# A change to a kernel

A Trainium2 kernel in raw Bass. Each change is traced through the code before it is run; then its result is given, and at the end why.

## The inputs

From the reference program:

~~~python
D_MODEL = 1024
BATCH = 1
SEQ = 512
DEPTH = 1
CHUNK = 64
N_META = 16
META_PAD = (CHUNK - N_META % CHUNK) % CHUNK
RMS_EPS = 1e-6
GLA_HEADS = 4
GLA_DK = D_MODEL // 8
GLA_DV = D_MODEL // 4
GLA_GATE_RANK = 16
GLA_GATE_NORM = 16.0
GLA_QK = GLA_HEADS * GLA_DK
GLA_VW = GLA_HEADS * GLA_DV
SSD_D_INNER = 2 * D_MODEL
SSD_HEADDIM = 64
SSD_HEADS = SSD_D_INNER // SSD_HEADDIM
SSD_GROUPS = 4
SSD_HPG = SSD_HEADS // SSD_GROUPS
SSD_STATE = 128
SSD_CONV = 4
SSD_BC = SSD_GROUPS * SSD_STATE
SSD_XBC = SSD_D_INNER + 2 * SSD_BC
PEER_HEADS = 8
PEER_N_KEYS = 128
PEER_N_EXPERTS = PEER_N_KEYS * PEER_N_KEYS
PEER_KEY_DIM = 256
PEER_HALF = PEER_KEY_DIM // 2
PEER_TOPK = 16
PEER_BLOCK = 256
IN_SPLITS = (GLA_QK, GLA_QK, GLA_VW, GLA_VW, GLA_GATE_RANK, SSD_D_INNER, SSD_XBC, SSD_HEADS, D_MODEL, D_MODEL)
IN_WIDTH = GLA_QK * 2 + GLA_VW * 2 + GLA_GATE_RANK + SSD_D_INNER + SSD_XBC + SSD_HEADS + 2 * D_MODEL
MIX_W = D_MODEL
HEAD_DIM = 64
ATTN_W = MIX_W // 2
def setup_inputs(seed=0):
    out = dict(first_inputs(seed))
    for name, value in second_inputs(seed + 1).items():
        if name != "x":
            out[name + "_2"] = value
    return out
def setup_inputs(seed=0):
    import zlib
    import numpy as np
    out = dict(_drawn_inputs(seed))
    spreads = {}
    factors = {'attn_sinks_2': 5.375,
     'mix_post_norm_2': 3.501,
     'ffn_pre_norm_2': 3.547,
     'conv_b_2': 6.953,
     'ffn_post_norm_2': 4.627}
    for name, (base, spread) in spreads.items():
        noise = np.random.default_rng([zlib.crc32(name.encode()), seed]).standard_normal(out[name].shape)
        drawn = base * np.exp(spread * noise) if base else spread * noise
        out[name] = __import__('jax').numpy.asarray(drawn.astype(out[name].dtype))
    for name, factor in factors.items():
        out[name] = (out[name] * factor).astype(out[name].dtype)
    return out
~~~

## The kernel

This version passes the check below. Parts that the changes do not touch are left out, as marked.

~~~python
from contextlib import ExitStack
import numpy as np
import concourse.bass as bass
from concourse import mybir
F32 = mybir.dt.float32
F32R = mybir.dt.float32r
U32 = mybir.dt.uint32
F16 = mybir.dt.float16
ALU = mybir.AluOpType
ACT = mybir.ActivationFunctionType
AX = mybir.AxisListType.X
P = 128
D = 1024
KD = D // P
SEQ = 512
META = 16
L = META + SEQ
NB = SEQ // P
# ... lines 19 to 44 left out
def constants():
# ... lines 46 to 75 left out
    arg = (np.arange(SEQ, dtype=f)[None, :] * angle[:, None]).astype(f)
# ... lines 77 to 79 left out
class Core:
    def __init__(self, nc, ctx):
        self.nc, self.ctx = nc, ctx
        self.banks = ctx.enter_context(nc.psum_tensor("banks", [P, 8, 512], F32))
# ... lines 84 to 95 left out
    def sems(self, phase, names):
        self.in_use += [self.nc.alloc_semaphore(name=f"{phase}_{n}") for n in names.split()]
        return self.in_use[-len(names.split()):]
# ... lines 99 to 127 left out
def load_phase(k, name, pairs):
    (loaded,) = k.sems(name, "loaded")
# ... lines 130 to 135 left out
def store_phase(k, name, to, source):
    (stored,) = k.sems(name, "stored")
    with k.nc.Block() as block:
        @block.sync
        def _(sp):
            sp.dma_start(to, source).then_inc(stored, 16)
            sp.wait_ge(stored, 16)
def norm_phase(k, name, src, dst, weight, groups, tiles, n, add=None):
# ... lines 144 to 146 left out
    squared, square_used, summed, root, recip, scaled = k.sems(name, "squared square_used summed root recip scaled")
    with ExitStack() as ctx:
# ... lines 149 to 154 left out
        with nc.Block() as block:
            @block.scalar
            def _(act):
                act.wait_ge(scaled, 1)
# ... lines 159 to 184 left out
            def _(dve):
                nc.vector.memset(eps[:], EPS).then_inc(scaled, 1)
                done = 1
                for g in range(groups):
                    dve.wait_ge(root, g + 1)
                    if g >= 2:
                        dve.wait_ge(scaled, done)
                    nc.vector.reciprocal(rstd[:, g % 2, :], std[:, g % 2, :]).then_inc(recip, 1)
                    dve.wait_ge(recip, g + 1)
                    for t in range(tiles):
                        m = g * tiles + t
                        if weight is None:
                            nc.vector.tensor_tensor(dst[:, m, :], src[:, m, :], rstd[:, g % 2, :],
                                                    ALU.mult).then_inc(scaled, 1)
                        else:
                            nc.vector.scalar_tensor_tensor(dst[:, m, :], src[:, m, :], weight[:, m:m + 1],
                                                           rstd[:, g % 2, :], ALU.mult, ALU.mult).then_inc(scaled, 1)
                        done += 1
                if add is not None:
                    for m in range(groups * tiles):
                        dve.wait_ge(scaled, 2 + m)
# ... lines 206 to 213 left out
def split_phase(k, name, src, pair, tiles):
    nc = k.nc
    high_done, low_done = k.sems(name, "high_done low_done")
# ... lines 217 to 227 left out
def product_phase(k, name, w_dram, x, kt, mt, n, finish, dst=None, other=None, at=0, source=None, silu_from=None,
# ... lines 229 to 236 left out
    product, psum_read, gate_out, written, high_done, low_done = k.sems(
        name, "product psum_read gate_out written high_done low_done")
    x_high, x_low, x_low_pool = k.sems(name, "x_high x_low x_low_pool") if source is not None else (None,) * 3
    w_in = k.sems(name, " ".join(f"w_in{r}" for r in range(raws)))
    gated = finish in ("times_silu", "times_gate", "gate_add")
    func = {"silu": ACT.Silu, "times_silu": ACT.Silu, "times_gate": ACT.Sigmoid, "gate_add": ACT.Sigmoid}.get(finish, ACT.Copy)
    with ExitStack() as ctx:
        def sb(nm, shape, dt=F32):
            return ctx.enter_context(nc.sbuf_tensor(f"{name}_{nm}", shape, dt))
# ... lines 246 to 262 left out
        with nc.Block() as block:
# ... lines 264 to 275 left out
            def _(pe):
# ... lines 277 to 283 left out
                with pe.Fori(0, mt // U) as g:
                    for r in range(U):
                        pe.wait_ge(low_done, g * U + (r + 1 + raws))
                        pe.wait_ge(psum_read, g * U + (r + 1))
                        for c in range(kt):
                            cols = slice(c * P, (c + 1) * P)
# ... lines 290 to 356 left out
def chunk_cols(c):
    return slice(0, META) if c == 0 else slice(META + (c - 1) * CH, META + c * CH)
def block_cols(b):
    return slice(META + b * P, META + (b + 1) * P)
def gla_phase(k, name, following, hn, low, gate_w, wq, wk, wv, o):
# ... lines 362 to 364 left out
    (q_done, k_done, v_done, gate_done, gate_abs, gate_exp, gate_ln, lg_done, g_done, g_last, e_done, to_last,
     prod, kdt_done, att_done, blocks_done, kdt_ready, v_ready, kv_done, state, att_copy, att_ready, o_done, o_out, head_gate, cleared,
     high_done, low_done, across_done, across_ready) = k.sems(
# ... lines 368 to 370 left out
    with ExitStack() as ctx:
        def sb(n, shape):
            return ctx.enter_context(nc.sbuf_tensor(f"{name}_{n}", shape, F32))
# ... lines 374 to 378 left out
        ab, abm, lg, lgm = sb("ab", [P, SEQ]), sb("abm", [META, P]), sb("lg", [P, SEQ]), sb("lgm", [META, P])
# ... lines 380 to 387 left out
        S = sb("S", [P, NB, GLA_DV])
# ... lines 389 to 392 left out
        tokens = slice(META, L)
        halves = (slice(0, CH), slice(CH, P))
# ... lines 395 to 400 left out
        def first_half(b):
            return slice(META + b * P, META + b * P + CH)
        def second_half(b):
            return slice(META + b * P + CH, META + (b + 1) * P)
# ... lines 405 to 408 left out
        with nc.Block() as block:
# ... lines 410 to 428 left out
            def _(pe):
# ... lines 430 to 471 left out
                def values(h):
# ... lines 473 to 476 left out
                    for b in range(NB + 1):
                        cols = block_cols(b) if b < NB else slice(0, P)
# ... lines 479 to 562 left out
            def _(dve):
# ... lines 564 to 582 left out
                for h in range(GLA_HEADS):
# ... lines 584 to 589 left out
                    nc.vector.tensor_copy(glast[:, 1:9], B[:, 6, CH - 1:SEQ:CH]).then_inc(g_last, 1)
# ... lines 591 to 637 left out
def ssd_phase(k, name, following, d, h, ln_mix, pre, hn, low, w_xbc, conv, skip, dt, bias, a_log, acum, e_acum, to_end, e_total, e_total_m, y, spare,
# ... lines 639 to 645 left out
    (high_done, low_done, cleared, product, tap, convolved, act_done, skipped, x_turned, x_used, b_turned, b_out, cb_done, row_in0, row_in1,
     diff, absd, seg, m_ready, kv_done, decayed, state, inter_scaled, y_done, y_tok, y_turned, y_out, z_out, z_gated) = k.sems(
        name, "high_done low_done cleared product tap convolved act_done skipped x_turned x_used b_turned b_out cb_done row_in0 row_in1 "
              "diff absd seg m_ready kv_done decayed state inter_scaled y_done y_tok y_turned y_out z_out z_gated")
    (weights_in, consts_in, others_in, w_scaled, small_done, small_out, dt_turned, squared, added, square_sum, root, recip, spread, r_out,
     dt_scaled, low_scaled, pre_high, pre_low, full_done, x_high, x_low, scaled, set_up, biased, abs_done, u_done, v, exps, neg, sums, summed,
     end_diff, e_diff, rows_out, rows_stored) = k.sems(
        name, "weights_in consts_in others_in w_scaled small_done small_out dt_turned squared added square_sum root recip spread r_out "
              "dt_scaled low_scaled pre_high pre_low full_done x_high x_low scaled set_up biased abs_done u_done v exps neg sums summed "
              "end_diff e_diff rows_out rows_stored")
    PIECES, SLOTS, SMALL = 4, 3, 2 * SSD_HEADS
    h_in = k.sems(name, " ".join(f"h_in{i}" for i in range(PIECES)))
    n, nx = (NB + 1) * SSD_HEADS, NB * SSD_HEADS
    with ExitStack() as ctx:
        def sb(n, shape):
            return ctx.enter_context(nc.sbuf_tensor(f"{name}_{n}", shape, F32))
# ... lines 662 to 668 left out
        S = sb("S", [P, 4, H * HD])
# ... lines 670 to 684 left out
        full, meta = slice(0, P), slice(0, META)
# ... lines 686 to 706 left out
        with nc.Block() as block:
# ... lines 708 to 807 left out
            def _(pe):
# ... lines 809 to 841 left out
                def sums_of_a():
                    pe.wait_ge(neg, 1)
                    pe.wait_ge(r_out, 1)
                    m = slice(nx, n)
# ... lines 846 to 943 left out
                def state_part(g, c):
                    b, half = (c - 1) // 2, (c - 1) % 2
                    rr = meta if c == 0 else slice(half * CH, half * CH + CH)
# ... lines 947 to 957 left out
                def within(g, b):
# ... lines 959 to 963 left out
                    for h in range(H):
                        for i in range(2):
                            rr = slice(i * CH, i * CH + CH)
# ... lines 967 to 1046 left out
            def _(act):
# ... lines 1048 to 1057 left out
                def first_tap(m):
                    if m < T:
                        act.wait_ge(scaled, m + 1)
# ... lines 1061 to 1191 left out
            def _(dve):
# ... lines 1193 to 1265 left out
                def scale(m):
                    dve.wait_ge(product, m + 1)
                    to = B[:, pair(m):pair(m) + 2, 0:264]
                    nc.vector.tensor_tensor(to, to, r_all.rearrange(two, h=2), ALU.mult).then_inc(scaled, 1)
# ... lines 1270 to 1420 left out
DENSE = SEQ - P
# ... lines 1422 to 1453 left out
def queries_phase(k, name, following, h, weight, w_q, pre, hb, q, normed, sq, total, turned, keys, keys_loaded, ranks, top, idx):
# ... lines 1455 to 1461 left out
    (eps_set, x_high, x_low, high_done, low_done, product, squared, added, square_sum, root, recip, spread, spread_out, evicted,
     scaled, hb_high, hb_low) = k.sems(
        name, "eps_set x_high x_low high_done low_done product squared added square_sum root recip spread spread_out evicted "
              "scaled hb_high hb_low")
    w_in = k.sems(name, " ".join(f"w_in{r}" for r in range(RING)))
    with ExitStack() as ctx:
        def sb(nm, shape, dt=F32):
            return ctx.enter_context(nc.sbuf_tensor(f"{name}_{nm}", shape, dt))
        raw, high, low = k.raw, k.high, k.low
        eps, std, by_token, r_all = sb("eps", [P, 1]), sb("std", [P, NB]), sb("by_token", [P, NB]), sb("r_all", [P, SEQ])
        with nc.Block() as block:
# ... lines 1473 to 1484 left out
            def _(pe):
# ... lines 1486 to 1519 left out
                pe.wait_ge(scaled, KD)
# ... lines 1521 to 1524 left out
            def _(act):
# ... lines 1526 to 1536 left out
                def normed_high(c):
                    act.wait_ge(scaled, c + 1)
# ... lines 1539 to 1565 left out
            def _(dve):
# ... lines 1567 to 1605 left out
                for m in range(4, TILES + 2):
# ... lines 1607 to 1620 left out
                    if 4 <= m < 4 + KD:
                        c = m - 4
                        nc.vector.scalar_tensor_tensor(normed[:, c, :], h[:, c, :], weight[:, c:c + 1], r_all[:], ALU.mult, ALU.mult
                                                       ).then_inc(scaled, 1)
# ... lines 1625 to 1627 left out
                    if 6 <= m < 6 + KD:
                        c = m - 6
                        dve.wait_ge(hb_high, c + 1)
                        dve.wait_ge(scaled, c + 1)
# ... lines 1632 to 1640 left out
def begin_load_phase(k, name, pairs):
    (begun,) = k.sems(name, "begun")
# ... lines 1643 to 1657 left out
def experts_phase(k, name, following, q, out, keys, hb, u, v, u_rows, by_token, gathered, early, w_dram, ws, es, ranks, tops, idxs, norm_weight, norm_gain):
# ... lines 1659 to 1669 left out
    (passed, exp_need, exp_done, turned, chosen_out, hot_equal, hot_done, spread_done, copied,
     u_high, u_low, u_low_tail, u_done, gelu, v_high, v_low, v_done, a_full, a_high, a_low,
     row_index, tables, spread_tables, dotted, dot_gelu, row_weight, v_used, block_done, out_act, out_dve) = k.sems(
# ... lines 1673 to 1675 left out
    rows_in = k.sems(name, " ".join(f"rows_in{r}" for r in range(ROW_SLOTS)))
    vrows_in = k.sems(name, " ".join(f"vrows_in{r}" for r in range(ROW_SLOTS_V)))
    raw_in, es_in = (k.sems(name, " ".join(f"{n}_in{r}" for r in range(RING))) for n in ("raw", "es"))
    ws_in = k.sems(name, " ".join(f"ws_in{r}" for r in range(RING // 2)))
    a_stored = k.sems(name, "a_stored0 a_stored1")
    (w_stored,) = k.sems(name, "w_stored")
    with ExitStack() as ctx:
        def sb(n, shape, dt=F32):
            return ctx.enter_context(nc.sbuf_tensor(f"{name}_{n}", shape, dt))
# ... lines 1685 to 1718 left out
        def dense_of(b):
            return slice((b - 1) * P, b * P)
# ... lines 1721 to 1725 left out
        with nc.Block() as program:
            @program.sync
            def _(sp):
                def store_part(half, part):
                    if part == 0:
                        sp.wait_ge(copied, (half + 1) * GROUPS)
                    r = slice(part * KEYS_PART, (part + 1) * KEYS_PART)
# ... lines 1733 to 1768 left out
            def _(pe):
# ... lines 1770 to 1776 left out
                def spread(n):
# ... lines 1778 to 1781 left out
                    for i in range(PER):
                        of_token = slice(i * P, (i + 1) * P)
# ... lines 1784 to 1798 left out
                for t in range(TILES):
# ... lines 1800 to 1804 left out
                    for c in range(KD):
                        last = product3(nc, B[:, t % 2, 0:DENSE], [a[:, c * P:(c + 1) * P] for a in u_places[t % 3]],
                                        [a[:, c, P:SEQ] for a in hb], c == 0, c == KD - 1)
# ... lines 1808 to 1821 left out
                def down(t, first, end):
                    for b in range(BLOCKS):
                        for part in range(2):
# ... lines 1825 to 1827 left out
                            last = product3(nc, B[:, bank, :], [a[:, t % 2, b * P:(b + 1) * P] for a in (ah, al)],
                                            [a[:, t % 2, part * SEQ:(part + 1) * SEQ] for a in (high, low)], first, end)
# ... lines 1830 to 1862 left out
            def _(act):
# ... lines 1864 to 1889 left out
                def choose(b):
                    act.wait_ge(turned, b)
                    groups_of = slice((b - 1) * P // PER, b * P // PER)
# ... lines 1893 to 1904 left out
                scores_copy(slice(0, 1), 1)
                scores_copy(slice(1, NB), 2)
# ... lines 1907 to 1945 left out
                for b in range(BLOCKS):
                    act.wait_ge(block_done, b + 1)
                    nc.scalar.activation(sums[:, b, 0:SEQ], B[:, SUM_BANKS[b][0], :], ACT.Copy).then_inc(out_act, 1)
# ... lines 1949 to 1987 left out
            def _(dve):
# ... lines 1989 to 2205 left out
                for b in range(BLOCKS):
                    dve.wait_ge(block_done, b + 1)
                    nc.vector.tensor_copy(sums[:, b, SEQ:2 * SEQ], B[:, SUM_BANKS[b][1], :]).then_inc(out_dve, 1)
                dve.wait_ge(k.ahead_high, k.split_ahead + 2)
                nc.vector.tensor_tensor(low[:, 1, :], raw[:, 1, :], high[:, 1, :].bitcast(F32), ALU.subtract).then_inc(k.ahead_low, 1)
def ssd_out_phase(k, name, first_head, w_z, w_up, w_gb, x, y, pair, norm_weight, mixed):
# ... lines 2212 to 2215 left out
    (product, psum_read, psum_added, high_done, low_done, silu_done, gated, squared, added, square_sum, root, recip, scaled,
     x_high, x_low, gate_done, eps_set, mixed_sum) = k.sems(
        name, "product psum_read psum_added high_done low_done silu_done gated squared added square_sum root recip scaled "
              "x_high x_low gate_done eps_set mixed_sum")
    w_in = k.sems(name, " ".join(f"w_in{r}" for r in range(RING)))
# ... lines 2221 to 2232 left out
    with ExitStack() as ctx:
        def sb(nm, shape, dt=F32):
            return ctx.enter_context(nc.sbuf_tensor(f"{name}_{nm}", shape, dt))
        raw, high, low = k.raw, k.high, k.low
        silu, sq, std = sb("silu", [P, 2, SEQ]), sb("sq", [P, 4, SEQ]), sb("std", [P, SEQ])
        eps = sb("eps", [P, 1])
        with nc.Block() as block:
# ... lines 2240 to 2278 left out
            def _(act):
# ... lines 2280 to 2306 left out
                def root_of(g):
                    act.wait_ge(square_sum, g + 1)
                    act.wait_ge(eps_set, 1)
                    if g >= 1:
                        act.wait_ge(scaled, 4 * g)
                    nc.scalar.activation(std[:], B[:, BUF + g % 2, :], ACT.Sqrt, bias=eps[:, 0:1], scale=1.0 / (4 * P)
                                         ).then_inc(root, 1)
                def pair_high(t):
                    act.wait_ge(scaled, t + 1)
# ... lines 2316 to 2332 left out
            def _(dve):
# ... lines 2334 to 2354 left out
                def scale(t):
                    dve.wait_ge(recip, t // 4 + 1)
                    dve.wait_ge(gated, t + 1)
                    nc.vector.scalar_tensor_tensor(y[:, t, :], y[:, t, :], norm_weight[:, t:t + 1], std[:], ALU.mult, ALU.mult
                                                   ).then_inc(scaled, 1)
# ... lines 2360 to 2388 left out
def gla_out_phase(k, name, following, w_gout, w_up, w_ga, w_out, x, o, pair, norm_weight, mixed, h):
# ... lines 2390 to 2393 left out
    (product, psum_read, psum_added, high_done, low_done, gated, squared, added, square_sum, root, recip, scaled,
     x_high, x_low, gate_out, mixed_sum, eps_set) = k.sems(
        name, "product psum_read psum_added high_done low_done gated squared added square_sum root recip scaled "
              "x_high x_low gate_out mixed_sum eps_set")
    w_in = k.sems(name, " ".join(f"w_in{r}" for r in range(RING)))
    sources = [w[m] for w in (w_gout, w_up, w_ga, w_out) for m in range(KD)]
    PAIR_AT = {5: (0, 1), 6: (2, 3), 7: (4,), 8: (5,), 9: (6, 7)}
    with ExitStack() as ctx:
        def sb(nm, shape, dt=F32):
            return ctx.enter_context(nc.sbuf_tensor(f"{name}_{nm}", shape, dt))
        raw, high, low = k.raw, k.high, k.low
        gates, sq, std = sb("gates", [P, 2, SEQ]), sb("sq", [P, KD, SEQ]), sb("std", [P, GLA_HEADS, SEQ])
        eps = sb("eps", [P, 1])
        with nc.Block() as block:
# ... lines 2408 to 2440 left out
            def _(act):
# ... lines 2442 to 2468 left out
                def pair_high(c):
                    act.wait_ge(gated, c + 1)
                    act.wait_ge(scaled, c + 1)
# ... lines 2472 to 2503 left out
            def _(dve):
# ... lines 2505 to 2518 left out
                def scale(t):
                    dve.wait_ge(recip, t // 2 + 1)
                    dve.wait_ge(gated, min(t + 1, KD))
                    nc.vector.scalar_tensor_tensor(o[:, t, :], o[:, t, :], norm_weight[:, t:t + 1], std[:, t // 2, :], ALU.mult,
                                                   ALU.mult).then_inc(scaled, 1)
# ... lines 2524 to 2575 left out
def att_parts_of(spare_weights):
    return [a[:].rearrange("p r (c n) -> p (r c) n", n=SEQ) for a in spare_weights]
# ... lines 2578 to 2583 left out
def second_mixer_phase(k, name, source, following, h, first_norm, gain, second_norm, pair, spare_weights, qkg, key, value, loads, sinks, out, x3):
# ... lines 2585 to 2605 left out
    (gains, own_copied, own_turned, summed, x_high, x_low, high_done, low_done, product, squared, added, plain_squared, plain_added,
     square_sum, root, recip, spread, spread_out, evicted, scaled, silu_done, values_out, value_block, loaded) = k.sems(
        name, "gains own_copied own_turned summed x_high x_low high_done low_done product squared added plain_squared plain_added "
              "square_sum root recip spread spread_out evicted scaled silu_done values_out value_block loaded")
    w_in = k.sems(name, " ".join(f"w_in{r}" for r in range(RING)))
    (scored, masked, max_done, exp_done, inv, normed, turned, turned_out, o_done, o_out) = k.sems(
        name, "scored masked max_done exp_done inv normed turned turned_out o_done o_out")
    (rotated, cosd, sind, pair_done, outer, inner_done, att_ready, kz_turned, kz_copied, kv_done, state, ro_done, ro_out,
     mean_done, centred, r_squared, var_done, var_out, r_root, r_inv, r_normed, final, r_spread) = k.sems(
# ... lines 2615 to 2625 left out
    def block(b):
        return slice(b * P, (b + 1) * P)
    blocks = "p (b n) -> p b n"
    with ExitStack() as ctx:
        def sb(nm, shape, dt=F32):
            return ctx.enter_context(nc.sbuf_tensor(f"{name}_{nm}", shape, dt))
# ... lines 2632 to 2635 left out
        sq, total = sb("sq", [P, SLOTS, SEQ]), sb("total", [P, 2, SEQ])
        eps, both = sb("eps", [P, 2]), sb("both", [P, KD])
# ... lines 2638 to 2644 left out
        qx, kz, S, r_both = out[:, 4, :], out[:, 5, :], out[:, 6, :].rearrange("p (b n) -> p b n", b=NB), out[:, 7, :]
        tc, ts = sq[:, 0:2, :], sq[:, 2:4, :]
        qp, kp = total[:, 0, :], total[:, 1, :]
        cent, o, r_sq, att, kzt = x3[:, 0:4, :], x3[:, 4, :], x3[:, 5, :], x3[:, 6, :], x3[:, 7, :]
# ... lines 2649 to 2652 left out
        with nc.Block() as program:
# ... lines 2654 to 2668 left out
            def _(pe):
# ... lines 2670 to 2734 left out
                def scores(g):
# ... lines 2736 to 2742 left out
                    for kv in range(KV_HEADS):
                        r = slice(kv * A_HD, kv * A_HD + A_HD)
# ... lines 2745 to 2785 left out
                def ret_inner(t):
                    if t == 0:
                        pe.wait_ge(scaled, KD)
# ... lines 2789 to 3031 left out
            def _(dve):
# ... lines 3033 to 3057 left out
                def scale(c):
                    if c == 0:
                        dve.wait_ge(spread_out, 2)
                    nc.vector.scalar_tensor_tensor(h[:, c, :], h[:, c, :], first_norm[:, c:c + 1], o, ALU.mult, ALU.mult
                                                   ).then_inc(scaled, 1)
# ... lines 3063 to 3182 left out
def mixer_out_phase(k, name, following, w_out, mix, pair, att_pair, post_norm, x3, spread_bank):
# ... lines 3184 to 3186 left out
    (eps_set, x_high, x_low, high_done, low_done, product, copied, squared, added, square_sum, root, recip, spread) = k.sems(
        name, "eps_set x_high x_low high_done low_done product copied squared added square_sum root recip spread")
    w_in = k.sems(name, " ".join(f"w_in{r}" for r in range(RING)))
    with ExitStack() as ctx:
        def sb(nm, shape, dt=F32):
            return ctx.enter_context(nc.sbuf_tensor(f"{name}_{nm}", shape, dt))
        raw, high, low = k.raw, k.high, k.low
        sq, total = sb("sq", [P, SLOTS, SEQ]), sb("total", [P, SEQ])
        eps, std, by_token = sb("eps", [P, 1]), sb("std", [P, NB]), sb("by_token", [P, NB])
        with nc.Block() as block:
# ... lines 3197 to 3229 left out
            def _(act):
# ... lines 3231 to 3241 left out
                def copy(m):
                    nc.scalar.activation(x3[:, m, :], B[:, m % BUF, :], ACT.Copy, scale=post_norm[:, m:m + 1]).then_inc(copied, 1)
# ... lines 3244 to 3263 left out
                        act.wait_ge(product, KD - 1)
                        k.split_high(act)
                    evict(m - 2)
                act.wait_ge(k.ahead_in[1], 16 * (k.loaded_ahead + 1))
                nc.scalar.activation(high[:, 1, :], raw[:, 1, :], ACT.Copy).then_inc(high_done, 1)
                act.wait_ge(eps_set, 1)
                act.wait_ge(square_sum, 1)
                nc.scalar.activation(std[:], B[:, BUF, 0:NB], ACT.Sqrt, bias=eps[:, 0:1], scale=1.0 / D).then_inc(root, 1)
            @block.vector
            def _(dve):
                def weight_low(m):
                    if m < 2:
                        dve.sem_inc(low_done, 1)
                        return
                    dve.wait_ge(high_done, m + 1)
                    nc.vector.tensor_tensor(low[:, m % 2, :], raw[:, m % RING, :], high[:, m % 2, :].bitcast(F32), ALU.subtract
                                            ).then_inc(low_done, 1)
                nc.vector.memset(eps[:], EPS).then_inc(eps_set, 1)
                weight_low(0)
                weight_low(1)
                for c in range(ATT_CHUNKS, KD):
                    if c == KD - 1:
                        dve.wait_ge(x_high, 1)
                    nc.vector.tensor_tensor(pair[1][:, c, :], mix[:, c, :], pair[0][:, c, :].bitcast(F32), ALU.subtract
                                            ).then_inc(x_low, 1)
                for m in range(2, KD + 2):
                    if m < KD:
                        weight_low(m)
                    if m == KD + 1:
                        k.split_low(dve)
                    if m >= 3:
                        dve.wait_ge(squared, m - 1)
                        if m >= 4:
                            dve.wait_ge(added, m - 3)
                        nc.vector.tensor_tensor(total[:], total[:], sq[:, (m - 2) % SLOTS, :], ALU.add).then_inc(added, 1)
                dve.wait_ge(root, 1)
                nc.vector.reciprocal(by_token[:], std[:]).then_inc(recip, 1)
                dve.wait_ge(high_done, KD + 1)
                nc.vector.tensor_tensor(low[:, 1, :], raw[:, 1, :], high[:, 1, :].bitcast(F32), ALU.subtract).then_inc(low_done, 1)
def feed_forward_phase(k, name, x2, x3, post_bank, pre_norm, out_norm, pair, w_up, taps, y, w_down, out):
    nc = k.nc
    B = k.banks
# ... lines 3306 to 3311 stand in the diff
    DOWN_END = [max(s for s, (t, _) in enumerate(DOWN) if t == m) + 1 for m in range(KD)]
    TAPS_AT = [min(t + LAG, UP + (t - UP + 4) // 2) for t in range(UP - 1)] + [UP + 2]
    GELU_AT = [min(2 * f + LAG + 1, UP + f - FT + 2) for f in range(FT)]
# ... lines 3315 to 3324 stand in the diff
    sources = [w_up[m] for m in range(UP)] + [w_down[m, :, j * KD * P:j * KD * P + width(UP + s)] for s, (m, j) in enumerate(DOWN)]
    with ExitStack() as ctx:
        def sb(nm, shape, dt=F32):
            return ctx.enter_context(nc.sbuf_tensor(f"{name}_{nm}", shape, dt))
        raw, high, low = k.raw, k.high, k.low
        conv, ge = sb("conv", [P, RING, SEQ]), sb("ge", [P, 2, SEQ])
# ... lines 3331 to 3336 stand in the diff
            return (range(NB), range(0, NB // 2), range(NB // 2, NB))[i]
        def half(i):
            return slice(i * HALF, (i + 1) * HALF)
        def weight(a, m):
            return (high, low)[a][:, m % 2, :] if m < WEIGHTS - 1 else pair[a][:].rearrange("p c n -> p (c n)")[:, 0:KD * P]
        def down_bank(m):
            return B[:, BUF + m % 3, :]
        with nc.Block() as block:
            @block.sync
            def _(sp):
                for m in range(RING, WEIGHTS):
                    sp.wait_ge(low_done, m - RING + 1)
                    sp.dma_start(raw[:, m % RING, 0:width(m)], sources[m]).then_inc(w_in[m % RING], 16)
                for i in range(2):
                    for c in range(0, KD, 2):
                        sp.wait_ge(out_ready_pool, i * KD // 2 + c // 2 + 1)
                        sp.wait_ge(out_ready, i * KD // 2 + c // 2 + 1)
                        sp.dma_start(out[:, c:c + 2, half(i)], x2[:, c:c + 2, half(i)]).then_inc(stored, 16)
                sp.wait_ge(stored, 16 * KD)
            @block.tensor
            def _(pe):
                def square_sums(i, bank):
                    for b in blocks_of(i):
                        last = nc.tensor.matmul(bank[:, b:b + 1], total[:, b * P:(b + 1) * P], k.const("ones")[:, 0:1],
                                                start=True, stop=True)
                    last.then_inc(square_sum, 1)
                def spread_root(i, bank):
                    pe.wait_ge(recip, i + 1)
                    for b in blocks_of(i):
                        last = nc.tensor.matmul(bank[:, b * P:(b + 1) * P], by_token[:, i, b:b + 1].to_broadcast([P, P]),
                                                k.const("ident"), start=True, stop=True)
                    last.then_inc(spread, 1)
                def up_chunk(m, c):
                    last = product3(nc, B[:, m % BUF, :], [a[:, m % 2, c * P:(c + 1) * P] for a in (high, low)],
                                    [a[:, c, :] for a in pair], c == 0, c == KD - 1)
                    if c == KD - 1:
                        last.then_inc(product, 1)
                keep_running(k, 0, 7)
                pe.wait_ge(low_done, 1)
                for c in range(KD):
                    pe.wait_ge(x_low, c + 1)
                    up_chunk(0, c)
                    if c == BEHIND:
# ... lines 3380 to 3424 left out
                spread_root(2, B[:, 3, :])
            @block.scalar
            def _(act):
                def weight_high(m):
                    if m < 2:
                        act.sem_inc(high_done, 1)
                        return
                    if m < RING:
                        k.wait_ahead(act, m)
                    else:
                        act.wait_ge(w_in[m % RING], 16 * (m // RING))
                    if 2 <= m < WEIGHTS - 1:
                        act.wait_ge(product, m - 1)
                    nc.scalar.activation(weight(0, m)[:, 0:width(m)], raw[:, m % RING, 0:width(m)], ACT.Copy).then_inc(high_done, 1)
                def root_of(i, bank):
                    act.wait_ge(square_sum, i + 1)
                    at = slice(blocks_of(i)[0], blocks_of(i)[-1] + 1)
                    nc.scalar.activation(std[:, i, at], bank[:, at], ACT.Sqrt, bias=eps[:, 0:1], scale=1.0 / D).then_inc(root, 1)
                def gelu_part(f):
                    act.wait_ge(tap, 3 * (2 * f) + 3)
                    if f >= 2:
                        act.wait_ge(y_full, f - 1)
                    nc.scalar.activation(ge[:, f % 2, :], conv[:, 2 * f % RING, :], ACT.Gelu_apprx_tanh).then_inc(gelu, 1)
                def high_part(f):
                    act.wait_ge(y_full, f + 1)
                    nc.scalar.activation(y[0][:, f, :], conv[:, (2 * f + 1) % RING, :], ACT.Copy).then_inc(y_high, 1)
                def evict(m):
                    act.wait_ge(product, UP + DOWN_END[m])
                    if m == 0:
                        act.wait_ge(y_low, FT)
                    if m > SLOTS:
                        act.wait_ge(out_added, m - SLOTS)
                    nc.scalar.activation(x2[:, m, :], down_bank(m), ACT.Copy, scale=out_norm[:, m:m + 1]).then_inc(copied, 1)
                    nc.scalar.activation(total if m == 0 else conv[:, m % SLOTS, :], down_bank(m), ACT.Square).then_inc(out_squared, 1)
                def square(c):
                    if c > 5:
                        act.wait_ge(added, c - 5)
                    nc.scalar.activation(square_slot(c), x3[:, c, :], ACT.Square).then_inc(squared, 1)
                def evict_half(i):
                    act.wait_ge(product, UP + CHUNKS * LAST + 1 + i)
                    act.wait_ge(out_added, LAST - SLOTS)
                    nc.scalar.activation(conv[:, LAST % SLOTS, half(i)], B[:, 6 + i, 0:HALF], ACT.Square).then_inc(out_squared, 1)
                    nc.scalar.activation(x2[:, LAST, half(i)], B[:, 6 + i, 0:HALF], ACT.Copy, scale=out_norm[:, LAST:LAST + 1]
# ... lines 3468 to 3475 stand in the diff
                weight_high(2)
                square(KD - 2)
                square(KD - 1)
                weight_high(3)
                act.wait_ge(eps_set, 1)
                root_of(0, B[:, 5, :])
                weight_high(4)
                for m in range(5, WEIGHTS + 2):
                    if m < WEIGHTS:
                        weight_high(m)
                    if m in GELU_AT:
                        gelu_part(GELU_AT.index(m))
                    if m in Y_AT:
                        high_part(Y_AT.index(m))
                    if m == UP + DOWN_END[0]:
                        evict(0)
                    if m >= UP + 2 * CHUNKS + 1 and (m - UP - 1) % CHUNKS == 0 and m < WEIGHTS:
                        evict((m - UP - 1) // CHUNKS - 1)
                evict_half(0)
                root_of(1, B[:, 0, :])
                evict_half(1)
                root_of(2, B[:, 2, :])
            @block.vector
            def _(dve):
                def weight_low(m):
                    if m < 2:
                        dve.sem_inc(low_done, 1)
                        return
                    dve.wait_ge(high_done, m + 1)
                    nc.vector.tensor_tensor(weight(1, m)[:, 0:width(m)], raw[:, m % RING, 0:width(m)],
                                            weight(0, m)[:, 0:width(m)].bitcast(F32), ALU.subtract).then_inc(low_done, 1)
                def x_low_part(c):
                    dve.wait_ge(x_high, c + 1)
                    nc.vector.scalar_tensor_tensor(pair[1][:, c, :], x3[:, c, :], pre_norm[:, c:c + 1],
                                                   pair[0][:, c, :].bitcast(F32), ALU.mult, ALU.subtract).then_inc(x_low, 1)
                def add_square(c):
                    dve.wait_ge(squared, c + 1)
                    if c > 1:
# ... lines 3514 to 3520 stand in the diff
                    nc.vector.tensor_tensor(a, B[:, m % BUF, :], r_all, ALU.mult).then_inc(taken, 1)
                    if m % 2 == 0 and m >= RING:
                        dve.wait_ge(gelu, (m - RING) // 2 + 1)
                    if m % 2 == 1 and m >= RING:
                        dve.wait_ge(y_low, (m - RING) // 2 + 1)
                    dve.wait_ge(taken, m + 1)
                    nc.vector.tensor_scalar(to, a, taps[:, m, 2:3], taps[:, m, 3:4], ALU.mult, ALU.add).then_inc(tap, 1)
                    for s in (1, 2):
                        dve.wait_ge(tap, 3 * m + s)
                        nc.vector.scalar_tensor_tensor(to[:, s:SEQ], a[:, 0:SEQ - s], taps[:, m, 2 - s:3 - s], to[:, s:SEQ],
                                                       ALU.mult, ALU.add).then_inc(tap, 1)
                    if m % 2 == 1:
                        dve.wait_ge(gelu, m // 2 + 1)
                        dve.wait_ge(tap, 3 * m + 3)
                        nc.vector.tensor_tensor(to, ge[:, m // 2 % 2, :], to, ALU.mult).then_inc(y_full, 1)
                def low_part(f):
                    dve.wait_ge(y_high, f + 1)
                    nc.vector.tensor_tensor(y[1][:, f, :], conv[:, (2 * f + 1) % RING, :], y[0][:, f, :].bitcast(F32), ALU.subtract
                                            ).then_inc(y_low, 1)
                def add_last(i):
                    dve.wait_ge(out_squared, LAST + 1 + i)
                    dve.wait_ge(out_added, LAST - 1)
                    nc.vector.tensor_tensor(total[:, half(i)], total[:, half(i)], conv[:, LAST % SLOTS, half(i)], ALU.add
                                            ).then_inc(out_added, 1)
                def add_rest(i, c):
                    dve.wait_ge(out_scaled, i * KD + c + 1)
                    nc.vector.tensor_tensor(x2[:, c, half(i)], x2[:, c, half(i)], x3[:, c, half(i)], ALU.add).then_inc(out_ready, 1)
                nc.vector.memset(eps[:], EPS).then_inc(eps_set, 1)
                weight_low(0)
# ... lines 3550 to 3556 stand in the diff
                assemble(1)
                scale(2)
                for c in range(KD):
                    x_low_part(c)
                    if c + 3 < KD:
                        scale(c + 3)
                    if c + 2 < KD:
                        assemble(c + 2)
                weight_low(2)
                for c in range(1, KD):
                    add_square(c)
                weight_low(3)
                dve.wait_ge(root, 1)
                nc.vector.reciprocal(by_token[:, 0, :], std[:, 0, :]).then_inc(recip, 1)
# ... lines 3571 to 3576 stand in the diff
                    if 4 < m < WEIGHTS:
                        weight_low(m)
                    for t in range(UP):
                        if TAPS_AT[t] == m:
                            taps_of(t)
                    if m in Y_AT:
                        low_part(Y_AT.index(m))
                    if m >= UP + 2 * CHUNKS + 1 and (m - UP - 1) % CHUNKS == 0 and m < WEIGHTS:
                        t = (m - UP - 1) // CHUNKS - 1
                        dve.wait_ge(out_squared, t + 1)
                        if t > 1:
                            dve.wait_ge(out_added, t - 1)
                        nc.vector.tensor_tensor(total, total, conv[:, t % SLOTS, :], ALU.add).then_inc(out_added, 1)
                add_last(0)
                for i in range(2):
                    dve.wait_ge(root, 2 + i)
                    at = slice(i * NB // 2, (i + 1) * NB // 2)
                    nc.vector.reciprocal(by_token[:, 1 + i, at], std[:, 1 + i, at]).then_inc(recip, 1)
                    dve.wait_ge(spread, 2 + i)
                    dve.wait_ge(copied, KD + i)
                    for c in range(KD):
                        nc.vector.tensor_tensor(x2[:, c, half(i)], x2[:, c, half(i)], B[:, 1 + 2 * i, half(i)], ALU.mult
                                                ).then_inc(out_scaled, 1)
                        if c >= 2 and c % 2 == 0:
                            add_rest(i, c - 1)
                        if i == 0 and c == KD - 2:
                            add_last(1)
# ... lines 3604 to 3609 stand in the diff
                        nc.gpsimd.tensor_tensor(x2[:, c, half(i)], x2[:, c, half(i)], x3[:, c, half(i)], ALU.add
                                                ).then_inc(out_ready_pool, 1)
def tiled(w, width=P):
    kk, m = w.shape
    return np.ascontiguousarray(w.reshape(kk // P, P, m // width, width).transpose(2, 1, 0, 3)).reshape(m // width, P, -1)
def rows(w):
    return np.ascontiguousarray(w.reshape(-1, P, w.shape[1]).transpose(1, 0, 2))
def column(v):
    return np.ascontiguousarray(v.reshape(-1, P).T)
def layout(a):
    i = {}
    h0 = np.concatenate([a["meta_tokens"], a["x"][0]], 0)
    i["h0"] = rows(np.ascontiguousarray(h0.T))
    i["consts"], i["consts2"] = constants()
    w = a["w_in"][0]
    cut = np.cumsum([512, 512, 1024, 1024, 16, 2048, 3072, 32, 1024, 1024])
    q, kk, v, g_out, low, z, xbc, dt, ga, gb = np.split(w, cut[:-1], axis=1)
    i["wq"], i["wk"], i["wv"] = tiled(q), tiled(kk), tiled(v, GLA_DV)
    i["w_gout"], i["w_z"], i["w_ga"], i["w_gb"] = tiled(g_out), tiled(z), tiled(ga), tiled(gb)
    i["w_small"] = rows(np.concatenate([low, np.zeros_like(low), dt], 1))
    i["gate_w"] = np.concatenate([a["gla_w_gate2"][0], a["gla_b_gate"]], 0)
    c0 = SSD_GROUPS * 512
    group = [np.concatenate([c0 + np.arange(g * P, (g + 1) * P), c0 + 512 + np.arange(g * P, (g + 1) * P),
                             np.arange(g * 512, (g + 1) * 512)]) for g in range(SSD_GROUPS)]
    order = np.concatenate(group)
    i["w_xbc"] = tiled(xbc[:, order])
    taps = np.concatenate([a["ssd_conv_w"][0], a["ssd_conv_b"]], 0)[:, order]
    i["conv"] = np.ascontiguousarray(taps.reshape(5, SSD_GROUPS, 6, P).transpose(3, 1, 2, 0))
    every = lambda v: np.ascontiguousarray(np.broadcast_to(v, (P, v.shape[-1])))
    i["dt_bias"], i["a_log"] = every(a["ssd_dt_bias"]), every(a["ssd_a_log"])
    i["skip"] = column(np.repeat(a["ssd_d"][0], SSD_HD))
    i["ssd_norm"] = column(a["ssd_norm_w"][0])
    i["w_up_gla"], i["w_up_ssd"], i["w_out"] = tiled(a["w_up_gla"][0]), tiled(a["w_up_ssd"][0]), tiled(a["w_out"][0])
    i["ln_ffn"], i["ln_final"] = column(a["ln_ffn_w"][0]), column(a["ln_final_w"])
    i["w_q"] = tiled(a["peer_w_q"][0])
    i["keys"] = np.ascontiguousarray(a["peer_sub_keys"][0].reshape(2 * PEER_HEADS, KEYS, P).transpose(2, 0, 1))
    i["u"], i["v"], i["u_rows"] = tiled(a["peer_u"][0].T), a["peer_v"][0], a["peer_u"][0]
    w2 = a["w_in_2"][0]
    qa, ka, va, qr, kr, vr, gr = np.split(w2, np.cumsum([512, 128, 128, 512, 512, 512]), axis=1)
    pairs = np.concatenate([np.concatenate([np.arange(t * 64, t * 64 + 64), np.arange((t + 4) * 64, (t + 4) * 64 + 64)])
                            for t in range(4)])
    i["w_qkg2"] = tiled(np.concatenate([qa[:, pairs], qr, kr, gr], 1))
    i["w_kv2"] = rows(np.concatenate([ka, va, vr], 1))
# ... lines 3653 to 3656 left out
    both = np.concatenate([np.concatenate([np.arange(f * P, f * P + P), D_FF + np.arange(f * P, f * P + P)]) for f in range(FT)])
# ... lines 3658 to 3665 left out
def first_mixer(k, d, h, ln_ffn, ln_final, mix_pre):
    nc = k.nc
    with ExitStack() as ctx:
        def sb(n, shape):
            return ctx.enter_context(nc.sbuf_tensor(n, shape, F32))
# ... lines 3671 to 3675 left out
        with ExitStack() as scan:
# ... lines 3677 to 3696 left out
            y_pair = pair_of(nc, scan, "y", KD, SEQ)
# ... lines 3698 to 3705 left out
        pair = pair_of(nc, ctx, "mixer", KD, SEQ)
# ... lines 3707 to 3711 left out
def first_experts(k, d, hx, ln_ffn, ln_final):
    nc = k.nc
    with ExitStack() as ctx:
        def sb(n, shape):
            return ctx.enter_context(nc.sbuf_tensor(n, shape, F32))
        sb("gap_ahead_of_hb", [P, 72])
        hb = pair_of(nc, ctx, "hb", KD, SEQ)
        early = nc.dram_tensor("early_experts", (KEYS, P, DENSE), F32, kind="Internal").ap()
        w_dram = nc.dram_tensor("expert_weights", (KEYS // 2, KEYS, STORED // HALF, 2, HALF), F32, kind="Internal").ap()
        shared = sb("shared", [P, 2 * PEER_HEADS * SEQ + KEYS * HALF])
        q_end, q_block = 2 * PEER_HEADS * SEQ, 2 * PEER_HEADS * P
        n0 = q_end + 2 * PEER_HEADS * KEYS
        normed = shared[:, n0:n0 + KD * SEQ].rearrange("p (c n) -> p c n", n=SEQ)
        sq = shared[:, n0 + KD * SEQ:n0 + (KD + 4) * SEQ].rearrange("p (c n) -> p c n", n=SEQ)
# ... lines 3726 to 3735 left out
        ranks = k.sems("routing", "scored scores_out steps")
        tops = [sb(f"top{i}", [P, 2 * PEER_HEADS, TOPK]) for i in range(2)]
        idxs = [ctx.enter_context(nc.sbuf_tensor(f"idx{i}", [P, 2 * PEER_HEADS, TOPK], U32)) for i in range(2)]
        with ExitStack() as inner:
            pre = pair_of(nc, inner, "pre", KD, SEQ)
            k.loaded_ahead, k.split_ahead = k.loaded_ahead + 1, k.split_ahead + 1
            queries_phase(k, "pq", d["u"], hx, ln_ffn, d["w_q"], pre, hb, q, normed, sq, rows_ring[:, 0, 0:SEQ], by_token, keys, keys_loaded, ranks, tops, idxs)
# ... lines 3743 to 3746 left out
def second_block(k, d, x2, ln_final, final_gain, mix_pre, out):
    nc = k.nc
    with ExitStack() as ctx:
        def sb(n, shape):
            return ctx.enter_context(nc.sbuf_tensor(n, shape, F32))
        x3 = sb("x3", [P, KD, SEQ])
        norms = [sb(f"norm{i}", [P, KD]) for i in range(3)]
        taps = sb("taps", [P, 2 * FT, 4])
        with ExitStack() as inner:
# ... lines 3756 to 3759 left out
            pair = pair_of(nc, inner, "mixer2", KD, SEQ)
            mix = sb2("mix2", [P, KD, SEQ])
            spare_weights = [inner.enter_context(nc.sbuf_tensor(f"spare_{n}", [P, 2, KD * P], F32R)) for n in ("high", "low")]
            qkg = sb2("qkg", [P, 16, SEQ])
            key, value = sb2("key", [P, SEQ]), sb2("value", [P, NB, 5 * P])
# ... lines 3765 to 3768 left out
            second_mixer_phase(k, "mixers", lambda m: mixer_source(d["w_qkg2"], d["w_kv2"], m), d["w_out2"], x2, ln_final, final_gain, mix_pre, pair, spare_weights, qkg, key, value, loads, sinks,
                               mix, x3)
            k.free_stale()
            k.loaded_ahead, k.split_ahead = k.loaded_ahead + 1, k.split_ahead + 1
            mixer_out_phase(k, "out2", d["w_up2"], d["w_out2"], mix, pair, att_parts_of(spare_weights), norms[0], x3,
                            k.banks[:, 7, :])
        y_pair = pair_of(nc, ctx, "y_ff", FT, SEQ)
        pair = pair_of(nc, ctx, "ffn", KD, SEQ)
        k.loaded_ahead, k.split_ahead = k.loaded_ahead + 1, k.split_ahead + 1
        feed_forward_phase(k, "ff", x2, x3, k.banks[:, 7, :], norms[1], norms[2], pair, d["w_up2"], taps, y_pair, d["w_down2"],
                           out)
def program(nc, d, out):
    with ExitStack() as ctx:
# ... lines 3782 to 3785 left out
        x2 = h[:, :, META:L]
        first_experts(k, d, x2, ln_ffn, ln_final)
        second_block(k, d, x2, ln_final, ln_ffn, mix_pre, out)
def kernel(**inputs):
# ... lines 3790 to 3794 left out
    out = nc.dram_tensor("out_dram", (P, KD, SEQ), F32, kind="ExternalOutput").ap()
# ... lines 3796 to 3798 left out
    return np.ascontiguousarray(y.transpose(2, 1, 0)).reshape(1, SEQ, D)
~~~

## The check

Each version is built for the chip and then run in the instruction-level simulator with its race detector on. The run must end, and the outputs must be finite and agree with the reference within bounds. A version can fail by a data race, a semaphore race, a deadlock, NaN or inf, wrong values, a read of memory that it has not written, or a refusal by the build. The simulator fills memory that was never written with NaN and refuses most reads of bytes that still belong to an earlier tile.

## Change 1, to the kernel above

~~~diff
--- before.py
+++ after.py
@@ -3306,6 +3306,7 @@
     UP, CHUNKS = 2 * FT, 3
     WEIGHTS = UP + CHUNKS * KD
     BUF, SLOTS, LAG, HALF, LAST = 5, 4, 4, SEQ // 2, KD - 1
+    BODY = SEQ - P
     SUM_AFTER, SPREAD_AFTER = 2, 3
     BEHIND = 3
     DOWN = [(0, 0), (0, 1), (1, 0), (1, 1), (0, 2), (1, 2)] + [(m, j) for m in range(2, KD) for j in range(CHUNKS)]
@@ -3315,10 +3316,10 @@
     Y_AT = [min(2 * f + LAG + 2, UP + f - FT + 3) for f in range(FT)]
     (eps_set, scaled, assembled, x_high, x_low, high_done, low_done, product, squared, added, square_sum, root, recip, spread,
      spread_out, taken, tap, gelu, y_full, y_high, y_low, copied, out_squared, out_added, out_scaled, out_ready, out_ready_pool,
-     stored) = k.sems(
+     stored, tail_root, tail_scaled, tail_assembled) = k.sems(
         name, "eps_set scaled assembled x_high x_low high_done low_done product squared added square_sum root recip spread "
               "spread_out taken tap gelu y_full y_high y_low copied out_squared out_added out_scaled out_ready out_ready_pool "
-              "stored")
+              "stored tail_root tail_scaled tail_assembled")
     w_in = k.sems(name, " ".join(f"w_in{r}" for r in range(RING)))
     def width(m):
         return KD * P if m < UP or DOWN[m - UP][1] < 2 else FT * P - 2 * KD * P
@@ -3331,6 +3332,8 @@
         eps, std, by_token = sb("eps", [P, 1]), sb("std", [P, 3, NB]), sb("by_token", [P, 3, NB])
         total = ge[:, 0, :]
         r_all = x2[:, 2, :]
+        tail_bank = sb("tail_bank", [P, SEQ - BODY])
+        body, tail = slice(0, BODY), slice(BODY, SEQ)
         def square_slot(c):
             return total if c == 0 else ge[:, 1, :] if c % 5 == 1 else conv[:, (c - 2) % 5, :]
         def blocks_of(i):
@@ -3468,8 +3471,10 @@
                                          ).then_inc(copied, 1)
                 weight_high(0)
                 weight_high(1)
+                nc.scalar.activation(tail_bank[:], post_bank[:, tail], ACT.Copy).then_inc(tail_root, 1)
                 for c in range(KD):
                     act.wait_ge(assembled, c + 1)
+                    act.wait_ge(tail_assembled, c + 1)
                     nc.scalar.activation(pair[0][:, c, :], x3[:, c, :], ACT.Copy, scale=pre_norm[:, c:c + 1]).then_inc(x_high, 1)
                     if c < KD - 2:
                         square(c)
@@ -3514,7 +3519,7 @@
                         dve.wait_ge(added, c - 1)
                     nc.vector.tensor_tensor(total, total, square_slot(c), ALU.add).then_inc(added, 1)
                 def scale(c):
-                    nc.vector.tensor_tensor(x3[:, c, :], x3[:, c, :], post_bank, ALU.mult).then_inc(scaled, 1)
+                    nc.vector.tensor_tensor(x3[:, c, body], x3[:, c, body], post_bank[:, body], ALU.mult).then_inc(scaled, 1)
                 def taps_of(m):
                     a, to = x2[:, m % 2, :], conv[:, m % RING, :]
                     dve.wait_ge(product, m + 1)
@@ -3550,7 +3555,8 @@
                 weight_low(1)
                 def assemble(c):
                     dve.wait_ge(scaled, c + 1)
-                    nc.vector.tensor_tensor(x3[:, c, :], x3[:, c, :], x2[:, c, :], ALU.add).then_inc(assembled, 1)
+                    nc.vector.tensor_tensor(x3[:, c, body], x3[:, c, body], x2[:, c, body], ALU.add).then_inc(assembled, 1)
+                dve.wait_ge(tail_root, 1)
                 scale(0)
                 scale(1)
                 assemble(0)
@@ -3571,6 +3577,7 @@
                 weight_low(4)
                 dve.wait_ge(spread, 1)
                 dve.wait_ge(assembled, KD)
+                dve.wait_ge(tail_assembled, KD)
                 nc.vector.tensor_copy(r_all, B[:, 6, :]).then_inc(spread_out, 1)
                 dve.wait_ge(spread_out, 1)
                 for m in range(4, WEIGHTS + 2):
@@ -3604,6 +3611,11 @@
                     add_rest(i, KD - 1)
             @block.gpsimd
             def _(pool):
+                pool.wait_ge(tail_root, 1)
+                for c in range(KD):
+                    nc.gpsimd.tensor_tensor(x3[:, c, tail], x3[:, c, tail], tail_bank[:], ALU.mult).then_inc(tail_scaled, 1)
+                    pool.wait_ge(tail_scaled, c + 1)
+                    nc.gpsimd.tensor_tensor(x3[:, c, tail], x3[:, c, tail], x2[:, c, tail], ALU.add).then_inc(tail_assembled, 1)
                 for i in range(2):
                     for c in range(0, KD, 2):
                         pool.wait_ge(out_scaled, i * KD + c + 1)
~~~

### Trace

1. Hunks in order.
   - Constants: `BODY = 384`.
   - Semaphores: three new names, `tail_root`, `tail_scaled`, `tail_assembled`, on both sides of the `k.sems` call.
   - Buffers: new SBUF `tail_bank` `[128, 128]` F32; slices `body` 0:384 and `tail` 384:512.
   - Scalar: a Copy of `post_bank[:, tail]` (bank 7) into `tail_bank`, and a second wait before each `pair[0]` write.
   - Vector: `scale` and `assemble` shrink to `body`; a wait on `tail_root` goes before `scale(0)`; a wait on `tail_assembled` goes before the `r_all` copy.
   - Pool: eight mult/add pairs on `x3[:, c, tail]` ahead of the old output loop.

2. Names and shapes. The tuple gains three targets and the string gains the same three words in the same order, so unpacking and naming match. `tail_bank` is `SEQ - BODY` = 128 columns wide. `tail` also has 128 columns, so all Pool operands are `[128, 128]` and all Vector operands `[128, 384]`. The two slices cover 0:512 with no gap or overlap.

3. Operand legality. Pool must not touch PSUM, as the Trainium skill's PSUM page states. Its operands are `x3`, `tail_bank` and `x2`. `x3` comes from `sb("x3", ...)`, and `x2` is `h[:, :, META:L]`, already an SBUF operand of the later Pool add. Bank 7 is read only by Scalar and Vector. Scalar's PSUM read is fp32 at column 384, byte 1536 of the bank, which is aligned. Vector `scale` has one PSUM input.

4. Who writes bank 7 before the Scalar copy? In the call, `post_bank` is `k.banks[:, 7, :]`, also passed to `mixer_out_phase` as `spread_bank`. The spread lines there are left out. Vector formerly read all 512 columns as the first real work of this block, with no wait on a spread semaphore. Scalar now reads 384:512 of the same data at the same point, relying on the same block boundary. That boundary covers all engines only if `nc.Block()` joins them; its body is not printed. The phases pass data between different engines that way, for instance `x3` written by Scalar `copy` and read here by Vector.

5. Bank 7 collision. Scalar and Vector reading one bank and quadrant together is an error even for read with read, by the Trainium skill's PSUM page. Vector's first bank 7 read is `scale(0)`, and `dve.wait_ge(tail_root, 1)` stands before it. `tail_root` is incremented by the Scalar copy itself, so its arrival means completion. Scalar does not read bank 7 again until `down_bank(2)`, after products far later. On the tensor side, `up_chunk` uses `m % BUF`, banks 0 to 4; the first root uses bank 5 and the spread bank 6. `keep_running(k, 0, 7)` has an unseen body. If it wrote bank 7 it would already destroy what Vector reads there, so it cannot target that bank in a passing version.

6. Pool trips.
   - c=0: `pool.wait_ge(tail_root, 1)` makes `tail_bank` written. Mult increments `tail_scaled` to 1, wait for 1, the add increments `tail_assembled` to 1.
   - c=3: mult brings 4, wait 4, add gives 4.
   - c=7: 8, wait 8, add gives 8.
   
   The read after write on `x3[:, c, tail]` is held by the `tail_scaled` wait. Mult c+1 touches another chunk, so it needs nothing from add c. Only Pool increments these two semaphores, one instruction kind each, so each value has one meaning.

7. Disjointness on `x3`. Vector `scale(c)` writes 0:384 of chunk c while Pool writes 384:512. The bytes do not meet, in row positions c*2048+0..1535 against c*2048+1536..2047. `x2` is only read by both at this stage.

8. Consumers of the tail.
   - Scalar at c=0 waits `assembled >= 1` and `tail_assembled >= 1` before `pair[0][:, 0, :]`, and for c=7 it waits for 8 of each.
   - `square(c)` with c < 6 follows the wait of the same trip; `square(6)` and `square(7)` follow the whole loop.
   - Vector `x_low_part(c)` reads full `x3[:, c, :]` after `x_high >= c + 1`, whose increment comes from a Scalar instruction issued past the tail wait. So the tail is ordered through it.

9. Could Vector overwrite `x2` while Pool still reads it? `r_all = x2[:, 2, :]` includes its tail, which Pool reads at c=2. The copy into it follows `dve.wait_ge(tail_assembled, KD)`, so all eight adds are done. `taps_of` writes `x2[:, 0, :]` and `x2[:, 1, :]` later on Vector: the first call lies in the loop `for m in range(4, WEIGHTS + 2)`, after that wait. `evict(0)` on Scalar writes `x2[:, 0, :]` after `y_low` reaches FT, itself from Vector past the wait. Nothing remains exposed.

10. End of phase. The Vector `add_rest` and Pool output adds read whole halves of `x3`; half 1 is 256:512 and mixes Vector body columns with Pool tail columns. Vector has waited on `tail_assembled` 8. Pool waits on `out_scaled`, incremented by Vector long after `assembled` 8 was awaited. Both parts are ordered.

11. Deadlock. Scalar's copy comes after `weight_high(0)` and `weight_high(1)`, which are plain `sem_inc` for m < 2, so it starts at once. Vector then does scale 0, scale 1, assemble 0, and so on. Scalar waits for Vector and Pool; Pool waits only for `tail_root` and itself. Vector waits on `x_high`, which depends on Pool, and Pool never waits for Vector before `out_scaled`. There is no cycle.

12. Values and dtype. Tail arithmetic is (x3 * root) + x2 in F32, the same order as body. Scalar Copy of F32 adds only a passage through the engine's fp32 path. A change within rounding is the most to expect.

13. Space. `tail_bank` adds 512 bytes per partition. `FT`, `RING` and the persistent buffers are not printed, so a total cannot be formed. The phase holds `y_pair` and `pair` and is large, which leaves some risk. The three extra semaphores join 28 plus `RING` in this phase, fewer than the mixer phase allocates at once.

14. Weighing. No ordering fault was found. The riskiest new access is the Scalar read of bank 7 beside Vector's `scale`, closed by `dve.wait_ge(tail_root, 1)`. Next is the overwrite of `x2[:, 2, tail]`, closed by `dve.wait_ge(tail_assembled, KD)`. What stays open is the unseen SBUF total. The forecast is that the version will pass.

Verdict before the run: it passes the check (chance of passing: 90 in 100).

### Result

The version passed the check. It also gave the right result on a Trainium2 chip.

## Why change 1 passed

A near version failed with a data race:

~~~text
PsumBankConflict: PSUM bank conflict (core 0): DVE READ(banks) and the earlier Activation READ(banks) both use PSUM bank 7, partitions 0-31, and nothing orders them: the earlier instruction is Activation instruction #1411 and engine DVE is only synchronized with Activation instructions through #1410.
Prior Instruction I-22784 : ACT Activation out=[dt.float32@ff_tail_bank_set:[[128, 128], [1, 128]]] in=[dt.float32@banks_set+3968:[[4096, 128], [1, 128]], 0, 1, 0] func=ActivationFunctionType.Copy  update:S[ff_tail_root]++1
[cut]
~~~

From that version to this one:

~~~diff
--- before.py
+++ after.py
@@ -3557,4 +3557,5 @@
                     dve.wait_ge(scaled, c + 1)
                     nc.vector.tensor_tensor(x3[:, c, body], x3[:, c, body], x2[:, c, body], ALU.add).then_inc(assembled, 1)
+                dve.wait_ge(tail_root, 1)
                 scale(0)
                 scale(1)
~~~

The easiest place to break is bank 7. Scalar's new copy reads `post_bank[:, tail]`, columns 384 to 511, into `tail_bank`, and Vector's `scale(0)` reads `post_bank[:, body]`, columns 0 to 383. The columns are disjoint, but bank and partitions are the same. By the Trainium skill's PSUM page, two engines may not access one bank and quadrant at once, reads against reads included, and disjoint columns do not help.

`dve.wait_ge(tail_root, 1)` before `scale(0)` keeps them apart, because `tail_root` is incremented by the copy itself and so means its completion. The near version lacks only that line. Its message names a Vector read and the earlier Scalar read of bank 7, with Vector synchronized only through #1410 while the copy is #1411. The copy's offset 3968 is 7 * 512 + 384, the start of the tail in bank 7. The message does not print the Vector instruction; it is likely `scale(0)`, the first to read the bank there.

The other new accesses are ordered too. Pool's add waits on `tail_scaled`, Scalar waits on `tail_assembled` before each `pair[0]` write, and Vector waits for eight of them before `r_all` overwrites `x2[:, 2, :]`.

The trace in hindsight. The forecast was right. Step 5 decided it: it quoted the wait on `tail_root` and the read-against-read rule, and the near version confirms both. Recounted: 28 semaphores plus `RING` stood in this phase before the three new ones, and column 384 is byte 1536.

Step 5's exclusion of bank 7 for `keep_running(k, 0, 7)` rested on an unseen body and on the passing version, so it was a guess; step 4 leaned on the unprinted join of `nc.Block()`. The pass shows that neither led to a reported fault. It also settles step 13's doubt: the extra 512 bytes per partition fit.

To carry over. When part of a PSUM read moves to another engine, check that the two reads of that bank and quadrant are ordered by a wait on the first read's completion, even where both only read and their columns are disjoint.
